# A change to a kernel

A Trainium2 kernel in Tile for eight cores. Each change is traced through the code before it is run; then its result is given, and at the end why.

## The inputs

From the reference program:

~~~python
D_MODEL = 2048
BATCH = 1
SEQ = 256
DEPTH = 1
CHUNK = 64
HEAD_DIM = 128
N_MIX_HEADS = D_MODEL // HEAD_DIM
SB_HEADS = N_MIX_HEADS // 2
RET_HEADS = N_MIX_HEADS - SB_HEADS
SB_WIDTH = SB_HEADS * HEAD_DIM
RET_WIDTH = RET_HEADS * HEAD_DIM
MIX_WIDTH = SB_WIDTH + RET_WIDTH
IN_WIDTH = 3 * SB_WIDTH + 4 * RET_WIDTH
Q_BLOCK = 128
ROPE_THETA = 10000.0
PEER_HEADS = 8
PEER_KEYS = 128
PEER_EXPERTS = PEER_KEYS * PEER_KEYS
PEER_KEY_DIM = 256
PEER_HALF = PEER_KEY_DIM // 2
PEER_TOPK = 16
PEER_TOKEN_BLOCK = 128
LN_EPS = 1e-5
NORM_EPS = 1e-6
DEEPNORM_ALPHA = (2.0 * DEPTH) ** 0.25
DEEPNORM_BETA = (8.0 * DEPTH) ** -0.25
kernel_name = 'hybrid_sb_retention_peer_block'
_drawn_inputs = setup_float32
def setup_float32(seed: int = 0) -> dict:
    key = jax.random.key(0)
    ks = jax.random.split(key, 14)
    f32 = jnp.float32
    def nrm(k, shape, scale):
        return scale * jax.random.normal(k, shape, f32)
    return {
        'x': jax.random.normal(ks[0], (BATCH, SEQ, D_MODEL), f32),
        'w_in': nrm(ks[1], (DEPTH, D_MODEL, IN_WIDTH), D_MODEL ** -0.5),
        'sb_norm_w': 1.0 + nrm(ks[2], (DEPTH, SB_WIDTH), 0.02),
        'ret_norm_w': 1.0 + nrm(ks[3], (DEPTH, RET_WIDTH), 0.02),
        'w_out': nrm(ks[4], (DEPTH, MIX_WIDTH, D_MODEL), DEEPNORM_BETA * MIX_WIDTH ** -0.5),
        'ln1_w': 1.0 + nrm(ks[5], (DEPTH, D_MODEL), 0.02),
        'ln1_b': nrm(ks[6], (DEPTH, D_MODEL), 0.02),
        'w_pq': nrm(ks[7], (DEPTH, D_MODEL, PEER_HEADS * PEER_KEY_DIM), D_MODEL ** -0.5),
        'sub_keys': nrm(ks[8], (DEPTH, PEER_HEADS, 2, PEER_KEYS, PEER_HALF), PEER_HALF ** -0.5),
        'expert_u': nrm(ks[9], (DEPTH, PEER_EXPERTS, D_MODEL), D_MODEL ** -0.5),
        'expert_v': nrm(ks[10], (DEPTH, PEER_EXPERTS, D_MODEL), DEEPNORM_BETA),
        'ln2_w': 1.0 + nrm(ks[11], (DEPTH, D_MODEL), 0.02),
        'ln2_b': nrm(ks[12], (DEPTH, D_MODEL), 0.02),
    }
def setup_float32(seed=0):
    import zlib
    import numpy as np
    out = dict(_drawn_inputs(seed))
    spreads = {}
    factors = {'ret_norm_w': 3.145, 'ln2_w': 8.46, 'ln2_b': 8.457, 'sb_norm_w': 2.842}
    for name, (base, spread) in spreads.items():
        noise = np.random.default_rng([zlib.crc32(name.encode()), seed]).standard_normal(out[name].shape)
        drawn = base * np.exp(spread * noise) if base else spread * noise
        out[name] = __import__('jax').numpy.asarray(drawn.astype(out[name].dtype))
    for name, factor in factors.items():
        out[name] = (out[name] * factor).astype(out[name].dtype)
    return out
def setup_inputs():
    return {k: jnp.asarray(v).astype(jnp.bfloat16) for k, v in setup_float32(0).items()}
~~~

## The kernel

This version passes the check below. Parts that the changes do not touch are left out, as marked.

~~~python
import math
from contextlib import ExitStack
import ml_dtypes
import numpy as np
import concourse.bass as bass
import concourse.tile as tile
from concourse import masks, mybir
BF = mybir.dt.bfloat16
F32 = mybir.dt.float32
U32 = mybir.dt.uint32
HF = mybir.dt.float16
ACT = mybir.ActivationFunctionType
OP = mybir.AluOpType
ALL = ("core_a", "core_b", "hbm")
GROUPS = [list(range(8))]
ALPHA = 2.0 ** 0.25
# ... lines 17 to 31 stand in the diff
    }
def _tables():
    inv = 10000.0 ** (-np.arange(0, 128, 2, dtype=np.float64) / 128)
    ang = np.arange(256)[None, :] * np.concatenate([inv, inv])[:, None]
    cs = np.concatenate([np.cos(ang), np.sin(ang)], 1)
    i = np.arange(256)
    dec = np.zeros((8, 128, 384))
    for h in range(8):
        lg = math.log1p(-(2.0 ** (-5.0 - h)))
        d = np.exp(lg * np.abs(i[:, None] - i[None, :])) * ((i[:, None] // 64) <= (i[None, :] // 64))
        dec[h, :, 0:256] = d[0:128]
        dec[h, :, 256:384] = d[128:256, 128:256]
    qs = np.ones((8, 128, 8))
    for c in range(8):
        for j in range(7):
            if (7 * c + j) // 8 in (0, 4):
                qs[c, :, j] = SCALE
    p = np.arange(128)
    tok = p // 8
    blk = (tok[:, None] == tok[None, :]) / 2048.0
    row = p % 8
    sel = (np.arange(8)[:, None] == row[None, :]).astype(np.float64)
    bf = ml_dtypes.bfloat16
    tab = np.zeros((8, 128, TABW), bf)
    tab[:, :, 0:512] = cs.astype(bf)
# ... lines 57 to 68 stand in the diff
    x = ins["x"][0]
    w_in = ins["w_in"][0].rearrange("(k p) c -> p k c", p=128)
    w_out = ins["w_out"][0].rearrange("(k p) c -> p k c", p=128)
    w_pq = ins["w_pq"][0].rearrange("(k p) c -> p k c", p=128)
    eu = ins["expert_u"][0].rearrange("(n p) d -> p n d", p=128)
    ev = ins["expert_v"][0].rearrange("(n p) d -> p n d", p=128)
    out = outs[0][0]
    V, S, G, P = nc.vector, nc.scalar, nc.gpsimd, nc.tensor
    C = es.enter_context(tc.sbuf_pool(name="consts", bufs=1))
    M = es.enter_context(tc.sbuf_pool(name="arena", bufs=1))
    PT = es.enter_context(tc.psum_pool(name="pt", bufs=2))
    PA = es.enter_context(tc.psum_pool(name="pa", bufs=6))
    def mm(o, l, r, start=False, stop=True):
        return P.matmul(o, lhsT=l, rhs=r, start=start, stop=stop, skip_group_check=True)
    def pa():
        return PA.tile([128, 512], F32, name="acc")
    def sync_after(ins_, other):
        tc.add_manual_dep(ins_.ins, other.ins.name, mybir.DependencyInfo(mybir.DependencyClass.Sync, mybir.DependencyReason.DATA), reason="gate")
    class Region:
        def __init__(self, lo, hi):
            self.cur, self.hi = lo * 1024, hi * 1024
        def tile(self, shape, dt, name):
            n = int(np.prod(shape[1:])) * (4 if dt in (F32, U32) else 2)
            n = (n + 31) // 32 * 32
            assert self.cur + n <= self.hi, (name, self.cur, n, self.hi)
            t_ = M.tile(shape, dt, name=name, offset=self.cur)
# ... lines 95 to 115 stand in the diff
    w2r = C.tile([128, 2, 256], F32, name="w2r")
    xres = C.tile([128, 2, 256], BF, name="xres")
    epsn = C.tile([128, 1], F32, name="epsn")
    epsl = C.tile([128, 1], F32, name="epsl")
    ebase = C.tile([128, 1], F32, name="ebase")
# ... lines 121 to 126 stand in the diff
    xT = Region(40, 48).tile([128, 16, 256], BF, "xT")
    wo = Region(48, 56).tile([128, 16, 256], BF, "wo")
    wp = Region(56, 64).tile([128, 16, 256], BF, "wp")
    uslot = [72, 104, 108] + [4 * i for i in range(8)] + [72] + [4 * i for i in range(4)]
    ust = [Region(o, o + 4) for o in uslot]
    masks.make_identity(nc, ident[:])
    V.tensor_copy(identh[:], ident[:])
    V.memset(epsn[:], NORM_EPS)
    V.memset(epsl[:], LN_EPS)
    V.memset(ebase[:], math.e)
    V.memset(ones8[:], 1.0)
    V.memset(o128[:], 1.0 / 128)
    V.memset(o2048[:], 1.0 / 2048)
    V.memset(negones[:], -1.0)
    V.tensor_scalar(cen[:], ident[:], -1.0 / 128, None, op0=OP.add)
    G.memset(trineg[:], -1.0)
    G.affine_select(out=trineg[:], in_=trineg[:], compare_op=OP.is_ge, fill=0.0, base=0, pattern=[[-1, 128]], channel_multiplier=1)
    G.memset(negmask[:], -30000.0)
    G.affine_select(out=negmask[:], in_=negmask[:], compare_op=OP.is_ge, fill=0.0, base=0, pattern=[[-1, 128]], channel_multiplier=1)
    G.memset(rot[:], 0.0)
    G.affine_select(out=rot[:], in_=rot[:], compare_op=OP.not_equal, fill=-1.0, base=-64, pattern=[[-1, 128]], channel_multiplier=1)
# ... lines 148 to 158 stand in the diff
    mcol = pid * 896
    xv = x.rearrange("(a p) d -> p a d", p=128)
    def load_x(a, b):
        nc.sync.dma_start(out=xs[:, :, a * 128 : b * 128], in_=xv[:, :, a * 128 : b * 128])
    def load_w(a, b):
        nc.sync.dma_start(out=win[:, a:b, :], in_=w_in[:, a:b, bass.ds(mcol, 896)])
    load_x(0, 2)
    load_w(0, 1)
    load_x(2, 4)
    load_w(1, 2)
    load_w(2, 4)
    load_x(4, 8)
    load_w(4, 6)
    load_w(6, 8)
# ... lines 173 to 182 stand in the diff
        d = nc.sync.dma_start(out=o, in_=i)
        if after is not None:
            sync_after(d, after)
        if len(bulk) >= depth:
            sync_after(d, bulk[-depth])
        bulk.append(d)
# ... lines 189 to 195 stand in the diff
            return V.tensor_copy(o, a)
        return S.copy(o, a)
    def warm(n):
        pt = pa()
        for j in range(n):
            mm(pt[:, 0:128], ident[:], ident[:], start=True)
    def x_chunk(a, b, eng):
        pt = PT.tile([128, 4, 2, 128], BF, name="tr")
        for k in range(a, b):
            for tt in range(2):
                P.transpose(pt[:, k - a, tt, :], xs[:, tt, k * 128 : (k + 1) * 128], ident[:])
        evac(eng, xT[:, a:b, :], pt[:, 0 : b - a].rearrange("p k a t -> p k (a t)"))
    pp = [pa() for _ in range(4)]
    def proj(ks, banks=range(4)):
        for k in ks:
            for i in [2 * b + h for b in banks for h in range(2)]:
                if i < 7 or k == 0:
                    mm(pp[i // 2][:, (i % 2) * 256 : (i % 2 + 1) * 256], win[:, k, (i % 7) * 128 : (i % 7 + 1) * 128], xT[:, k, :], start=(k == 0 and i % 2 == 0), stop=(k == 15))
    psj = Gt[:].bitcast(HF)
    V.memset(psj[:, 7, :], 0.0)
    V.memset(psj[:, 15, :], 0.0)
    warm(16)
    x_chunk(0, 2, 0)
# ... lines 219 to 227 stand in the diff
    proj(range(9, 12))
    def pj_evac(b, eng):
        for j in range(2 * b, min(2 * b + 2, 7)):
            src = pp[b][:, (j % 2) * 256 : (j % 2 + 1) * 256]
            if eng == 0:
                V.tensor_scalar(psj[:, j, :], src, qs[:, j : j + 1], None, op0=OP.mult)
            else:
                S.activation(psj[:, j, :], src, ACT.Copy, scale=qs[:, j : j + 1])
        n = min(2 * b + 2, 7)
        V.tensor_copy(psj[:, 8 + 2 * b : 8 + n, :], psj[:, 2 * b : n, :])
    for b in range(4):
        proj(range(12, 16), (b,))
        pj_evac(b, b % 2 if b < 3 else 0)
    Ap = Region(76, 104)
    Rp = Region(104, 115)
    Qp = Region(64, 72)
    snd = Ap.tile([128, 8, 256], HF, "snd")
    rcv = Ap.tile([128, 8, 256], HF, "rcv")
    pe_ = V.tensor_copy(snd[:], psj[:, bass.ds(pid, 8), :])
    class Block:
        def __init__(self, outs_):
            self.cm = tc.collective(replica_groups=GROUPS, shared_outs=outs_, sems=len(outs_))
            self.cc = self.cm.__enter__()
            self.i = 0
        def send(self, dst, src, **kw):
            sem = self.cc.sems[self.i]
            self.i += 1
            self.cc.remote_dma_broadcast_einops(dst, src, remote_sem=sem, **kw)
            return lambda: self.cc.wait_inc(sem, 16, acquire=[dst])
        def exch(self, dst, src, **kw):
            self.send(dst, src, **kw)()
        def close(self):
            self.cm.__exit__(None, None, None)
# ... lines 261 to 267 stand in the diff
        done = []
        for _ in range(n):
            u = next(units, None)
            if u is None:
                break
            i, hb = u
            if wide:
                pt = pa()[:].bitcast(BF).rearrange("p (j e) -> p j e", j=8)
            else:
                pt = PT.tile([128, 8, 128], BF, name="tr")[:]
            for j in range(8):
                k = hb * 8 + j
# ... lines 280 to 295 stand in the diff
    V.tensor_copy(skT[:], pk[:])
# ... lines 297 to 305 stand in the diff
    z = pa()
    mm(z[:, 0:256], part(1, 0, 128), part(0), start=True)
    mm(z[:, 256:384], part(1, 128, 256), part(0, 128, 256))
    mm(z[:, 0:128], ident[:], negmask[:])
    mm(z[:, 256:384], ident[:], negmask[:])
    pr = pa()
    for a in range(2):
        mm(pr[:, a * 256 : (a + 1) * 256], rot[:], part(3 + a), start=(a == 0))
    pv = pa()
    for kt in range(2):
        mm(pv[:, kt * 128 : (kt + 1) * 128], part(2, kt * 128, (kt + 1) * 128), ident[:], start=(kt == 0))
    for kt in range(2):
        mm(pv[:, 256 + kt * 128 : 256 + (kt + 1) * 128], part(5, kt * 128, (kt + 1) * 128), cen[:])
    warm(12)
    ab = Ap.tile([128, 384], F32, "ab")
    gs = Ap.tile([128, 256], F32, "gs")
    S.activation(ab[:], z[:, 0:384], ACT.Abs)
    S.activation(ab[:], ab[:], ACT.Exp, scale=-1.0)
    S.activation(ab[:], ab[:], ACT.Ln, bias=1.0)
    S.activation(gs[:], part(6), ACT.Exp, scale=-1.0)
    S.activation(gs[:], gs[:], ACT.Ln, bias=1.0)
    S.activation(gs[:], gs[:], ACT.Exp, scale=-1.0)
    r1 = Ap.tile([128, 2, 256], F32, "r1")
    r2 = Ap.tile([128, 2, 256], F32, "r2")
    rr = Ap.tile([128, 2, 256], HF, "rr")
    for a in range(2):
        V.tensor_tensor(r1[:, a, :], part(3 + a), cs[:, 0:256], op=OP.mult)
    V.tensor_tensor(r2[:], pr[:].rearrange("p (a t) -> p a t", a=2), cs[:, 256:512].unsqueeze(1).to_broadcast([128, 2, 256]), op=OP.mult)
    V.tensor_tensor(rr[:], r1[:], r2[:], op=OP.add)
    sp = Ap.tile([128, 384], HF, "sp")
    V.scalar_tensor_tensor(sp[:], z[:, 0:384], 0.0, ab[:], op0=OP.max, op1=OP.add)
    vv = Ap.tile([128, 512], HF, "vv")
    V.tensor_copy(vv[:], pv[:])
    ps = pa()
    mm(ps[:, 0:256], rr[:, 1, 0:128], rr[:, 0, :], start=True)
    mm(ps[:, 256:384], rr[:, 1, 128:256], rr[:, 0, 128:256])
    mm(z[:, 0:256], trineg[:], sp[:, 0:256])
    mm(z[:, 128:256], negones[:], sp[:, 256:384])
    mm(z[:, 256:384], trineg[:], sp[:, 256:384])
    warm(6)
    aT = Ap.tile([128, 384], HF, "aT")
    S.activation(aT[:], z[:, 0:384], ACT.Exp)
    sT = Ap.tile([128, 384], HF, "sT")
    V.tensor_tensor(sT[:], ps[:, 0:384], dec, op=OP.mult)
    pso, pro = pa(), pa()
    mm(pro[:, 0:256], vv[:, 256:384], sT[:, 0:256], start=True)
    mm(pro[:, 128:256], vv[:, 384:512], sT[:, 256:384])
    mm(pso[:, 0:256], vv[:, 0:128], aT[:, 0:256], start=True)
    mm(pso[:, 128:256], vv[:, 128:256], aT[:, 256:384])
    sq = Ap.tile([128, 512], BF, "sq")
    S.activation(sq[:, 256:512], pro[:, 0:256], ACT.Square)
    S.activation(sq[:, 0:256], pso[:, 0:256], ACT.Square)
    V.tensor_tensor(gs[:], part(6), gs[:], op=OP.mult)
    V.scalar_tensor_tensor(gs[:], gs[:], nw[:, 1:2], pro[:, 0:256], op0=OP.mult, op1=OP.mult)
    pn = [pa(), pa()]
    rs = Ap.tile([128, 512], F32, "rs")
    waits = []
    for h, dst in ((1, mxr), (0, mxs)):
        c = slice(h * 256, (h + 1) * 256)
        mm(pn[h][:, 0:256], o128[:], sq[:, c], start=True)
        S.activation(rs[:, c], pn[h][:, 0:256], ACT.Ln, bias=epsn[:])
        S.activation(rs[:, c], rs[:, c], ACT.Exp, scale=-0.5)
        if h:
            V.tensor_tensor(mixs[:, 1, :], gs[:], rs[:, c], op=OP.mult)
        else:
            g0 = V.scalar_tensor_tensor(mixs[:, 0, :], pso[:, 0:256], nw[:, 0:1], rs[:, c], op0=OP.mult, op1=OP.mult)
# ... lines 372 to 477 stand in the diff
    cand = Rp.tile([128, 2, 16, 16], F32, "cand")
    cand2 = Rp.tile([128, 2, 256], F32, "cand2")
    best = Rp.tile([128, 2, 16], F32, "best")
    pos = Rp.tile([128, 2, 16], U32, "pos")
    abu = Rp.tile([128, 2, 2, 16], U32, "abu")
    abf = Rp.tile([128, 2, 2, 16], BF, "abf")
    i16f = Rp.tile([128, 2, 2, 16], BF, "i16f")
    eq = Rp.tile([128, 2, 2, 16, 16], BF, "eq")
    gex = Rp.tile([128, 2, 16], F32, "gex")
    gsum = Rp.tile([128, 2, 2], F32, "gsum")
    pick = Rp.tile([128, 2, 3, 16], BF, "pick")
    iota16 = iota2[:, 0:32].rearrange("p (a b) -> p a b", b=2)[:, :, 0]
    for c in range(2):
        sc = [psc[c][:, tt * 128 : (tt + 1) * 128] for tt in range(2)]
        for tt in range(2):
            V.max(v16[:, tt, c, 0:8], sc[tt])
# ... lines 494 to 507 stand in the diff
    V.tensor_copy(i16f[:], i16[:])
    for tt in range(2):
        V.max(best[:, tt, 0:8], cf[tt])
    for tt in range(2):
        V.match_replace(cand2[:, tt, :], best[:, tt, 0:8], cf[tt], imm_value=-3e38)
    for tt in range(2):
        V.max(best[:, tt, 8:16], cand2[:, tt, :])
    for tt in range(2):
        V.tensor_scalar(gex[:, tt, :], best[:, tt, :], best[:, tt, 0:1], None, op0=OP.subtract)
        G.tensor_tensor(gex[:, tt, :], ebase[:].to_broadcast([128, 16]), gex[:, tt, :], op=OP.pow)
    for tt in range(2):
        V.max_index(pos[:, tt, 0:8], best[:, tt, 0:8], cf[tt])
        V.max_index(pos[:, tt, 8:16], best[:, tt, 8:16], cand2[:, tt, :])
    V.tensor_scalar(abu[:, :, 0, :], pos[:], 4, None, op0=OP.logical_shift_right)
    V.tensor_scalar(abu[:, :, 1, :], pos[:], 15, None, op0=OP.bitwise_and)
    V.tensor_copy(abf[:], abu[:])
    for tt in range(2):
        V.tensor_tensor(eq[:, tt], abf[:, tt].unsqueeze(3).to_broadcast([128, 2, 16, 16]), iota16.unsqueeze(1).unsqueeze(1).to_broadcast([128, 2, 16, 16]), op=OP.is_equal)
    for tt in range(2):
        V.tensor_tensor(eq[:, tt], eq[:, tt], i16f[:, tt].unsqueeze(2).to_broadcast([128, 2, 16, 16]), op=OP.mult)
    with nc.allow_low_precision("indices below 128 are exact"):
        for tt in range(2):
            V.tensor_reduce(pick[:, tt, 0:2, :], eq[:, tt], axis=mybir.AxisListType.X, op=OP.add)
# ... lines 531 to 540 stand in the diff
            P.transpose(ptk[:, tt, v, :], pick[:, tt, v, :], ident[:])
    psnd = Rp.tile([16, 8, 3, 32], BF, "psnd")
    for tt in range(2):
        V.tensor_copy(psnd[:, tt * 4 : (tt + 1) * 4], ptk[:, tt].rearrange("p v (s t) -> p s v t", s=4))
    exch(prcv[:].rearrange("p v t -> p (v t)"), psnd[:].rearrange("p s v t -> p (s v t)"), rearrange="R p (S f) -> S (R p) f")
    B1.close()
    fill(2, 1)
    u_tile(7)
    u_tile(8)
    Wp = Region(64, 96)
    O1 = Wp.tile([128, 16, 256], BF, "O1")
    O2 = Wp.tile([128, 16, 256], BF, "O2")
    Ws = Wp.tile([128, 128, 32], BF, "Ws")
    Wr = Wp.tile([128, 8, 16, 32], BF, "Wr")
    def r4(t_):
        return t_.rearrange("p a (i b) -> p a i b", b=2)
    def pk4(v):
        return prcv[:, v, :].rearrange("p (a b) -> p a b", b=2).unsqueeze(2).to_broadcast([128, 16, 128, 2])
    io4 = iota2[:].rearrange("p (i b) -> p i b", b=2).unsqueeze(1).to_broadcast([128, 16, 128, 2])
    B2 = Block([Wr[:].rearrange("p r i t -> p r (i t)")])
    W4 = [128, 4, 128, 2]
    io4 = iota2[:].rearrange("p (i b) -> p i b", b=2).unsqueeze(1).to_broadcast(W4)
    def w_group(g):
        a4 = slice(g * 4, g * 4 + 4)
        o1, o2 = r4(O1[:, a4, :]), r4(O2[:, a4, :])
        V.tensor_tensor(o1, io4, pk4(0)[:, a4], op=OP.is_equal)
        V.tensor_tensor(o2, io4, pk4(1)[:, a4], op=OP.is_equal)
        V.tensor_tensor(o2, o2, pk4(2)[:, a4], op=OP.mult)
        for hb in range(2):
            pw = pa()
            for s_ in range(4):
                t_ = hb * 4 + s_
                mm(pw[:, s_ * 128 : (s_ + 1) * 128], o2[:, t_ // 2, :, t_ % 2], o1[:, t_ // 2, :, t_ % 2], start=(s_ == 0))
            t0 = g * 8 + hb * 4
            S.copy(Ws[:, :, t0 : t0 + 4].rearrange("p i t -> p t i"), pw[:].rearrange("p (t i) -> p t i", t=4))
    for g in range(4):
        fill(2, 1)
        u_tile(9 + g)
        w_group(g)
    B2.exch(Wr[:].rearrange("p r i t -> p r (i t)"), Ws[:].rearrange("p i t -> p (i t)"), rearrange="R p (S f) -> S p R f")
    B2.close()
    for i in range(13, 16):
        fill(2, 1)
        u_tile(i)
    S.preload_act_table_set("natural_log_exp_and_others")
    for i in range(16):
        g_ = Gt[:, i, :].rearrange("p (r t) -> p r t", r=8)
        V.tensor_tensor(g_, g_, Wr[:, :, i, :], op=OP.mult)
    T = [Region(64 + 20 * tt, 84 + 20 * tt) for tt in range(2)]
    ob = [[T[tt].tile([128, 1024], BF, f"ob{tt}{h}") for h in range(2)] for tt in range(2)]
    orc = [[T[tt].tile([128, 8, 128], BF, f"orc{tt}{h}") for h in range(2)] for tt in range(2)]
    fg = [T[tt].tile([128, 8, 256], BF, f"fg{tt}") for tt in range(2)]
    B3 = Block([orc[0][0][:], orc[0][1][:], fg[0][:], orc[1][0][:], orc[1][1][:], fg[1][:]])
    def v_half(tt, h, mid=()):
        last = tt == 1 and h == 1
        ps_ = [pa() for _ in range(3 if last else 2)]
        def vm(i, c):
            vh = vt[i][:].rearrange("p (q h f) -> p h q f", q=8, h=2)[:, h]
            if last and c == 1:
                for d in range(2):
                    mm(ps_[1 + d][:, 0:256], Gt[:, i, tt * 128 : (tt + 1) * 128], vh[:, 4 + 2 * d : 6 + 2 * d, :], start=(i == 0), stop=(i == 15))
            else:
                mm(ps_[c][:], Gt[:, i, tt * 128 : (tt + 1) * 128], vh[:, 4 * c : 4 * c + 4, :], start=(i == 0), stop=(i == 15))
        for i in range(12 if last else 16):
            for c in range(2):
                vm(i, c)
            for at, f in mid:
                if at == i:
                    f()
        o = ob[tt][h]
        if last:
            for c in range(2):
                for i in range(12, 16):
                    vm(i, c)
            V.tensor_copy(o[:, 0:512], ps_[0][:])
            V.tensor_copy(o[:, 512:768], ps_[1][:, 0:256])
            S.copy(o[:, 768:1024], ps_[2][:, 0:256])
        else:
            for c in range(2):
                evac(c, o[:, c * 512 : (c + 1) * 512], ps_[c][:])
        B3.exch(orc[tt][h][:], o[:], rearrange="R (S t) (q f) -> S (t q) R f", sizes={"q": 8})
    ag, fo, fb, sm, pc, xa = ({}, {}, {}, {}, {}, {})
    def gather_sum(tt, h):
        hc = slice(h * 128, (h + 1) * 128)
# ... lines 625 to 629 left out
        if tt == 1 and h == 1:
            ps2 = pa()
            mm(ps2[:, 0:128], ident[:], xres[:, tt, hc], start=True, stop=False)
            for r in range(8):
                mm(ps2[:, 0:128], ident[:], orc[tt][h][:, r, :], stop=(r == 7))
            pc[tt, h] = ps2[:, 0:128]
        else:
            V.tensor_reduce(xa[tt][:, hc], orc[tt][h][:].rearrange("p r f -> p f r"), axis=mybir.AxisListType.X, op=OP.add)
            V.tensor_tensor(xa[tt][:, hc], xa[tt][:, hc], xres[:, tt, hc], op=OP.add)
            pc[tt, h] = xa[tt][:, hc]
        V.tensor_reduce(sm[tt, h][0][:, 0:1], pc[tt, h], axis=mybir.AxisListType.X, op=OP.add)
        S.activation(fo[tt][:, hc], pc[tt, h], ACT.Square, accum_out=sm[tt, h][1][:, 0:1])
    def apply(tt):
        pm = pa()
        for h in range(2):
            for w_ in range(2):
                mm(pm[:, w_ : w_ + 1], blk, sm[tt, h][w_][:, 0:1], start=(h == 0 and w_ == 0), stop=(h == 1))
        V.tensor_copy(ag[tt][:, 2:4], pm[:, 0:2])
        V.scalar_tensor_tensor(ag[tt][:, 1:2], ag[tt][:, 2:3], ag[tt][:, 2:3], ag[tt][:, 3:4], op0=OP.mult, op1=OP.subtract)
        S.activation(ag[tt][:, 1:2], ag[tt][:, 1:2], ACT.Ln, scale=-1.0, bias=epsl[:])
        S.activation(ag[tt][:, 1:2], ag[tt][:, 1:2], ACT.Exp, scale=-0.5)
        fb[tt] = T[tt].tile([128, 256], BF, f"fb{tt}")
        for h in range(2):
            hc = slice(h * 128, (h + 1) * 128)
            V.scalar_tensor_tensor(fo[tt][:, hc], pc[tt, h], ag[tt][:, 2:3], w2r[:, 0, hc], op0=OP.subtract, op1=OP.mult)
        V.scalar_tensor_tensor(fb[tt][:], fo[tt][:], ag[tt][:, 1:2], w2r[:, 1, :], op0=OP.mult, op1=OP.add)
        B3.exch(fg[tt][:], fb[tt][:], repeat="R p f -> S p R f")
# ... lines 657 to 666 left out
~~~

## The check

Each version is built for the chip and then run in the instruction-level simulator with its race detector on. The run must end, and the outputs must be finite and agree with the reference within bounds. A version can fail by a data race, a semaphore race, a deadlock, NaN or inf, wrong values, a read of memory that it has not written, or a refusal by the build. The simulator fills memory that was never written with NaN and refuses most reads of bytes that still belong to an earlier tile. Tile gives a tile its slot at its first write; tiles of one tag take their slots in the order in which the code first writes them, while other ready work may be reordered; a deadlock over slots is found when the kernel is built.

## Change 1, to the kernel above

~~~diff
--- before.py
+++ after.py
@@ -17,15 +17,13 @@
 SCALE = 128.0 ** -0.5
 LN_EPS = 1e-5
 NORM_EPS = 1e-6
-TABW = 1296
+TABW = 1280
 def input_shard_spec():
     return {
         "w_out": (None, None, ALL),
         "w_pq": (None, None, ALL),
         "sb_norm_w": (None, ALL),
         "ret_norm_w": (None, ALL),
-        "ln1_w": (None, ALL),
-        "ln1_b": (None, ALL),
         "sub_keys": (None, ALL, None, None, None),
         "expert_u": (None, ALL, None),
         "expert_v": (None, ALL, None),
@@ -57,12 +55,12 @@
     tab[:, :, 512:896] = dec.astype(bf)
     tab[:, :, 896:1152] = np.ascontiguousarray(blk.astype(np.float32)).view(bf)
     tab[:, 0:8, 1152:1280] = sel.astype(bf)
-    tab[:, :, 1280:1296] = np.ascontiguousarray(qs.astype(np.float32)).view(bf)
-    return tab.reshape(1024, TABW)
+    return tab.reshape(1024, TABW), qs.astype(np.float32).reshape(1024, 8)
 def kernel(tc, ins, outs):
     nc = tc.nc
     pid = nc.partition_id()
-    tab_d = nc.inline_tensor(_tables(), name="tables")
+    tab, qs = _tables()
+    tab_d = nc.inline_tensor(tab, name="tables"), nc.inline_tensor(qs, name="colscale")
     with ExitStack() as es:
         _build(tc, nc, pid, ins, outs, es, tab_d)
 def _build(tc, nc, pid, ins, outs, es, tab_d):
@@ -95,21 +93,22 @@
             self.cur += n
             return t_
     uT = C.tile([128, 16, 2048], BF, name="uT")
-    x1T = C.tile([128, 8, 2, 256], HF, name="x1T")
+    yT = [C.tile([128, 8, 258], HF, name=f"yT{j}") for j in range(2)]
     Gt = C.tile([128, 16, 256], BF, name="Gt")
     ident = C.tile([128, 128], BF, name="ident")
     identh = C.tile([128, 128], HF, name="identh")
     trineg = C.tile([128, 128], HF, name="trineg")
     negones = C.tile([128, 128], HF, name="negones")
     o128 = C.tile([128, 128], BF, name="o128")
-    o2048 = C.tile([128, 1], BF, name="o2048")
+    o2048 = C.tile([128, 1], HF, name="o2048")
     rot = C.tile([128, 128], BF, name="rot")
     negmask = C.tile([128, 128], BF, name="negmask")
     cen = C.tile([128, 128], BF, name="cen")
     iota2 = C.tile([128, 256], BF, name="iota2")
     tab = C.tile([128, TABW], BF, name="tab")
     cs, dec, sel = tab[:, 0:512], tab[:, 512:896], tab[0:8, 1152:1280]
-    blk, qs = tab[:, 896:1152].bitcast(F32), tab[:, 1280:1296].bitcast(F32)
+    blk = tab[:, 896:1152].bitcast(F32)
+    qs = C.tile([128, 8], F32, name="qs")
     nw = C.tile([128, 8], BF, name="nw")
     skn = C.tile([128, 2, 128], BF, name="skn")
     skT = C.tile([128, 2, 128], BF, name="skT")
@@ -121,6 +120,10 @@
     ones8 = C.tile([8, 128], F32, name="ones8")
     sts = C.tile([8, 512], F32, name="sts")
     prcv = C.tile([128, 3, 32], BF, name="prcv")
+    wb1 = C.tile([16, 2, 128], BF, name="wb1")
+    lnf = C.tile([128, 2, 16], F32, name="lnf")
+    nwn = C.tile([128, 16], F32, name="nwn")
+    wown = C.tile([128, 2], F32, name="wown")
     w2b = C.tile([8, 2, 256], BF, name="w2b")
     win = Region(0, 28).tile([128, 16, 896], BF, "win")
     xs = Region(32, 40).tile([128, 2, 2048], BF, "xs")
@@ -148,11 +151,12 @@
     G.affine_select(out=rot[:], in_=rot[:], compare_op=OP.not_equal, fill=1.0, base=64, pattern=[[-1, 128]], channel_multiplier=1)
     G.iota(iota2[:].rearrange("p (i b) -> p i b", b=2), pattern=[[1, 128], [0, 2]], base=0, channel_multiplier=0, allow_small_or_imprecise_dtypes=True)
     S.preload_act_table_set("natural_log_exp_and_others")
+    G.dma_start(out=qs[:], in_=tab_d[1][bass.ds(pid * 128, 128), :])
     G.dma_start(out=nw[:, 0:1], in_=ins["sb_norm_w"].rearrange("o p -> p o"))
     G.dma_start(out=nw[:, 1:2], in_=ins["ret_norm_w"].rearrange("o p -> p o"))
     G.dma_start(out=skn[:], in_=ins["sub_keys"][0, 0].rearrange("c k d -> k c d"))
-    G.dma_start(out=nw[:, 2:4], in_=ins["ln1_w"].rearrange("o (j p) -> p (o j)", p=128))
-    G.dma_start(out=nw[:, 4:6], in_=ins["ln1_b"].rearrange("o (j p) -> p (o j)", p=128))
+    for a, nm in enumerate(("ln1_w", "ln1_b")):
+        G.dma_start(out=wb1[:, a, :], in_=ins[nm][0].rearrange("(k p) -> k p", p=128))
     for a, nm in enumerate(("ln2_w", "ln2_b")):
         G.dma_start(out=w2b[:, a, :], in_=ins[nm][0].rearrange("(q f) -> q f", q=8))
     ms = es.enter_context(tc.manual_schedule(engines={mybir.EngineType.PE, mybir.EngineType.Activation, mybir.EngineType.DVE, mybir.EngineType.SP}))
@@ -173,10 +177,10 @@
     load_x(8, 12)
     load_w(8, 10)
     load_x(12, 16)
-    nc.sync.dma_start(out=tab[:], in_=tab_d[bass.ds(pid * 128, 128), :])
     load_w(10, 12)
     load_w(12, 14)
     load_w(14, 16)
+    nc.sync.dma_start(out=tab[:], in_=tab_d[0][bass.ds(pid * 128, 128), :])
     us = [None] * 16
     bulk = []
     def load(o, i, after=None, depth=99):
@@ -189,7 +193,7 @@
     def load_u(i, **kw):
         us[i] = ust[i].tile([128, 2048], BF, f"us{i}")
         load(us[i][:], eu[:, i, :], **kw)
-    for i in range(3):
+    for i in range(4):
         load_u(i)
     def evac(i, o, a):
         if i % 2 == 0:
@@ -219,9 +223,9 @@
     warm(3)
     x_chunk(2, 4, 1)
     warm(2)
-    proj(range(0, 2))
+    proj(range(0, 3))
     x_chunk(4, 8, 0)
-    proj(range(2, 6))
+    proj(range(3, 6))
     x_chunk(8, 12, 1)
     proj(range(6, 9))
     x_chunk(12, 16, 0)
@@ -261,7 +265,7 @@
     mxA = Region(64, 72)
     mxr = mxA.tile([128, 8, 256], HF, "mxr")
     mxs = mxA.tile([128, 8, 256], HF, "mxs")
-    B1 = Block([rcv[:], mxr[:], mxs[:], sts[:], x1T[:].rearrange("p r a t -> p r (a t)"), xres[:, 0, :], xres[:, 1, :], prcv[:].rearrange("p v t -> p (v t)")])
+    B1 = Block([rcv[:], mxr[:], mxs[:], sts[:], yT[0][:, :, 0:256], yT[1][:, :, 0:256], xres[:], prcv[:].rearrange("p v t -> p (v t)")])
     exch = B1.exch
     units = iter([(i, hb) for i in range(16) for hb in range(2)])
     def fill_pe(n, wide=False):
@@ -280,16 +284,17 @@
                 P.transpose(pt[:, j, :], us[i][:, k * 128 : (k + 1) * 128], ident[:])
             done.append((i, hb, pt))
         return done
+    gate = [None]
     def fill_ev(done, eng=None):
         for i, hb, pt in done:
-            evac(hb if eng is None else eng, uT[:, hb * 8 : (hb + 1) * 8, i * 128 : (i + 1) * 128], pt)
+            gate[0] = evac(hb if eng is None else eng, uT[:, hb * 8 : (hb + 1) * 8, i * 128 : (i + 1) * 128], pt)
     def fill(n, eng=None):
         for _ in range(n):
             fill_ev(fill_pe(1), eng)
     exch(rcv[:], snd[:], rearrange="R p S f -> S p R f")
-    load_u(3, after=pe_)
-    load(wo[:], w_out)
+    load(wo[:], w_out, after=pe_)
     load_u(4)
+    load_u(5)
     pk = PT.tile([128, 2, 128], BF, name="tr")
     for c in range(2):
         P.transpose(pk[:, c, :], skn[:, c, :], ident[:])
@@ -297,9 +302,16 @@
     pw2 = pa()
     mm(pw2[:], sel, w2b[:].rearrange("p a f -> p (a f)"), start=True)
     S.copy(w2r[:].rearrange("p a f -> p (a f)"), pw2[:])
-    nwf = C.tile([128, 2], F32, name="nwf")
-    S.copy(nwf[:], nw[:, 4:6])
-    fill(2)
+    pl = PT.tile([128, 2, 16], BF, name="tr")
+    for a in range(2):
+        P.transpose(pl[:, a, :], wb1[:, a, :], ident[0:16, 0:16])
+    S.copy(lnf[:], pl[:])
+    V.tensor_scalar(nwn[:], lnf[:, 0, :], -1.0, None, op0=OP.mult)
+    V.tensor_copy(wown[:], lnf[:, 0, bass.ds(pid * 2, 2)])
+    for j in range(2):
+        for a in range(2):
+            V.tensor_copy(yT[j][:, :, 256 + a], lnf[:, a, :].rearrange("p (r j) -> p r j", j=2)[:, :, j])
+    fill(3)
     def part(m, lo=0, hi=256):
         return rcv[:, bass.ds((pid + m + 1) // 8 + m, 1), lo:hi].rearrange("p a t -> p (a t)")
     mixs = Ap.tile([128, 2, 256], HF, "mixs")
@@ -372,106 +384,159 @@
         waits.append(B1.send(dst[:], mixs[:, h, :], repeat="R p f -> S p R f"))
     for w_ in waits:
         w_()
-    for i in range(5, 9):
-        load_u(i, after=g0 if i == 5 else None)
+    for i in range(6, 8):
+        load_u(i, after=g0 if i == 6 else None)
     held = fill_pe(2) + fill_pe(2, True)
     warm(12)
     Lp = Region(76, 96)
-    y = Lp.tile([128, 2, 256], F32, "y")
-    yb = Lp.tile([128, 2, 256], BF, "yb")
-    ysq = Lp.tile([128, 2, 256], BF, "ysq")
+    y = Lp.tile([128, 2, 256], HF, "y")
+    yw = Lp.tile([128, 2, 256], HF, "yw")
+    ysq = Lp.tile([128, 2, 256], HF, "ysq")
     py = [pa(), pa()]
     for j in range(2):
         for k in range(8):
             mm(py[j][:, 0:256], wo[:, k + 8, j * 128 : (j + 1) * 128], mxr[:, k, :], start=(k == 0), stop=False)
     for n_, u in enumerate(held):
         fill_ev([u], n_ % 2)
+    waits = []
     for j in range(2):
         for k in range(8):
             mm(py[j][:, 0:256], wo[:, k, j * 128 : (j + 1) * 128], mxs[:, k, :], stop=(k == 7))
         V.scalar_tensor_tensor(y[:, j, :], xT[:, bass.ds(pid * 2 + j, 1), :].rearrange("p a t -> p (a t)"), ALPHA, py[j][:, 0:256], op0=OP.mult, op1=OP.add)
         S.activation(ysq[:, j, :], y[:, j, :], ACT.Square)
-        V.tensor_copy(yb[:, j, :], y[:, j, :])
-    pst = pa()
+        V.tensor_scalar(yw[:, j, :], y[:, j, :], wown[:, j : j + 1], None, op0=OP.mult)
+        waits.append(B1.send(yT[j][:, :, 0:256], yw[:, j, :], repeat="R p f -> S p R f"))
+    pst = [pa(), pa()]
     for j in range(2):
-        mm(pst[0:1, 0:256], o2048[:], yb[:, j, :], start=(j == 0), stop=(j == 1))
-        mm(pst[0:1, 256:512], o2048[:], ysq[:, j, :], start=False, stop=(j == 1))
+        mm(pst[0][0:1, 0:256], o2048[:], y[:, j, :], start=(j == 0), stop=(j == 1))
+        mm(pst[1][0:1, 0:256], o2048[:], ysq[:, j, :], start=(j == 0), stop=(j == 1))
     st = Lp.tile([1, 512], F32, "st")
-    g1 = V.tensor_copy(st[:, 0:256], pst[0:1, 0:256])
-    S.copy(st[:, 256:512], pst[0:1, 256:512])
-    exch(sts[:], st[:], repeat="R p f -> S (R p) f")
-    for i in range(9, 12):
-        load_u(i, after=g1 if i == 9 else None)
-    fill(3, 0)
-    pst2 = pa()
-    mm(pst2[:, 0:256], ones8[:], sts[:, 0:256], start=True)
-    mm(pst2[:, 256:512], ones8[:], sts[:, 256:512])
-    held = fill_pe(2) + fill_pe(4, True)
-    m2 = Lp.tile([128, 256], F32, "m2")
-    S.activation(m2[:], pst2[:, 0:256], ACT.Square)
-    V.tensor_tensor(y[:], y[:], pst2[:, 0:256].unsqueeze(1).to_broadcast([128, 2, 256]), op=OP.subtract)
-    V.tensor_tensor(m2[:], pst2[:, 256:512], m2[:], op=OP.subtract)
-    S.activation(m2[:], m2[:], ACT.Ln, bias=epsl[:])
-    S.activation(m2[:], m2[:], ACT.Exp, scale=-0.5)
-    x1m = Lp.tile([128, 2, 256], HF, "x1m")
-    x1a = Lp.tile([128, 2, 256], BF, "x1a")
-    for j in range(2):
-        g2 = V.scalar_tensor_tensor(y[:, j, :], y[:, j, :], nw[:, 2 + j : 3 + j], m2[:], op0=OP.mult, op1=OP.mult)
-        if j == 0:
-            S.activation(x1m[:, j, :], y[:, j, :], ACT.Identity, bias=nwf[:, j : j + 1])
-        else:
-            V.tensor_scalar(x1m[:, j, :], y[:, j, :], nw[:, 4 + j : 5 + j], None, op0=OP.add)
-    exch(x1T[:].rearrange("p r a t -> p r (a t)"), x1m[:].rearrange("p a t -> p (a t)"), repeat="R p f -> S p R f")
-    load(wp[:], w_pq, after=g2)
-    for i in range(12, 16):
+    V.tensor_copy(st[:, 0:256], pst[0][0:1, 0:256])
+    S.copy(st[:, 256:512], pst[1][0:1, 0:256])
+    waits.append(B1.send(sts[:], st[:], repeat="R p f -> S (R p) f"))
+    for w_ in waits:
+        w_()
+    held = fill_pe(2)
+    for n_, u in enumerate(held):
+        fill_ev([u], n_ % 2)
+        if n_ == 0:
+            g1 = gate[0]
+    load(wp[:], w_pq, after=g1)
+    for i in range(8, 16):
         load_u(i)
-    for n_, u in enumerate(held):
-        fill_ev([u], (0, 1, 0, 1, 0, 0)[n_])
-    fill(2, 1)
-    for j in range(2):
-        V.tensor_scalar(x1a[:, j, :], y[:, j, :], nw[:, 4 + j : 5 + j], ALPHA, op0=OP.add, op1=OP.mult)
-    prs = pa()[:].bitcast(BF)[:, 0:512].rearrange("p (a b c) -> p a b c", a=2, b=2)
-    for tt in range(2):
-        for j in range(2):
-            P.transpose(prs[:, tt, j, :], x1a[:, j, tt * 128 : (tt + 1) * 128], ident[:])
-    x1n = Lp.tile([128, 2, 256], BF, "x1n")
-    S.copy(x1n[:], prs.rearrange("p a b c -> p a (b c)"))
-    for w_ in [B1.send(xres[:, tt, :], x1n[:, tt, :], rearrange="R (S t) f -> S (t R) f") for tt in range(2)]:
-        w_()
-    S.preload_act_table_set("gelu_and_others")
-    def u_tile(i):
-        ph = pa()
-        for k in range(16):
-            mm(ph[:, 0:256], uT[:, k, i * 128 : (i + 1) * 128], x1T[:, k // 2, k % 2, :], start=(k == 0), stop=(k == 15))
-        gel.append(S.activation(Gt[:, i, :], ph[:, 0:256], ACT.Gelu))
-        for v in VAT.get(i, ()):
-            load(vt[v][:], ev[:, v, :], after=gel[i - 2])
+    NR = 4
+    KO = list(range(0, 16, 2)) + list(range(1, 16, 2))
     gel, vt = [], []
     VSLOT = [8, 9, 10, 11, 12, 13, 14, 15, 4, 5, 6, 7, 0, 1, 2, 3]
     VAT = {3: (0, 1), 4: (2, 3), 5: (4, 5), 6: (6,), 7: (7,)} | {i: (i,) for i in range(8, 16)}
     for i in range(16):
         vt.append(M.tile([128, 2048], BF, name=f"v{i}", offset=4096 * VSLOT[i]))
-    for i in range(3):
-        u_tile(i)
+    def raw_mm(o, w_, ks):
+        for k in ks:
+            mm(o[:, 0:258], w_(k), yT[k % 2][:, k // 2, :], start=(k == KO[0]), stop=(k == KO[-1]))
+    def uw_(i):
+        return lambda k: uT[:, k, i * 128 : (i + 1) * 128]
+    wb = Lp.tile([128, 6, 2], F32, "wb")
+    tt_ = [Lp.tile([128, 256], F32, f"tt{i}") for i in range(3)]
+    mean = Lp.tile([128, 256], F32, "mean")
+    rstd = Lp.tile([128, 256], F32, "rstd")
+    def center(n, ps_):
+        V.tensor_copy(wb[:, n, :], ps_[:, 256:258])
+        t_ = tt_[n % 3]
+        V.scalar_tensor_tensor(t_[:], mean[:], wb[:, n, 0:1], ps_[:, 0:256], op0=OP.mult, op1=OP.subtract)
+        V.tensor_tensor(t_[:], t_[:], rstd[:], op=OP.mult)
+        return t_
+    def gelu(i, src, **kw):
+        gel.append(S.activation(Gt[:, i, :], src, ACT.Gelu, **kw))
+        for v in VAT.get(i, ()):
+            load(vt[v][:], ev[:, v, :], after=gel[i - 2])
+    def raw_gelu(i, ps_):
+        t_ = center(i, ps_)
+        gelu(i, t_[:], scale=-1.0, bias=wb[:, i, 1:2])
+    pr_ = [pa(), pa()]
+    for i in range(2):
+        raw_mm(pr_[i], uw_(i), KO[:8])
+    pst2 = [pa(), pa()]
+    for a in range(2):
+        mm(pst2[a][:, 0:256], ones8[:], sts[:, a * 256 : (a + 1) * 256], start=True)
+    for i in range(2):
+        raw_mm(pr_[i], uw_(i), KO[8:])
+    m2 = Lp.tile([128, 256], F32, "m2")
+    mr = Lp.tile([128, 256], HF, "mr")
+    rsh = Lp.tile([128, 256], HF, "rsh")
+    S.activation(m2[:], pst2[0][:, 0:256], ACT.Square)
+    V.tensor_copy(mean[:], pst2[0][:, 0:256])
+    V.tensor_tensor(m2[:], pst2[1][:, 0:256], m2[:], op=OP.subtract)
+    S.activation(m2[:], m2[:], ACT.Ln, bias=epsl[:])
+    S.activation(rstd[:], m2[:], ACT.Exp, scale=-0.5)
+    S.preload_act_table_set("gelu_and_others")
+    V.tensor_tensor(mr[:], mean[:], rstd[:], op=OP.mult)
+    V.tensor_copy(rsh[:], rstd[:])
+    Xp = Region(96, 104)
+    x1T = [Xp.tile([128, 8, 256], HF, f"x1T{j}") for j in range(2)]
+    At = [Lp.tile([128, 4, 256], HF, f"At{j}") for j in range(2)]
+    def norm_c(j, rs_):
+        for r in rs_:
+            k = 2 * r + j
+            if j == 0:
+                S.activation(x1T[j][:, r, :], mr[:], ACT.Identity, scale=nwn[:, k : k + 1], bias=lnf[:, 1, k : k + 1])
+            else:
+                G.tensor_scalar(x1T[j][:, r, :], mr[:], nwn[:, k : k + 1], lnf[:, 1, k : k + 1], op0=OP.mult, op1=OP.add)
+    def norm_a(j, h):
+        eng = G if j else V
+        q_ = slice(4 * h, 4 * h + 4)
+        eng.tensor_tensor(At[j][:], yT[j][:, q_, 0:256], rsh[:].unsqueeze(1).to_broadcast([128, 4, 256]), op=OP.mult)
+        eng.tensor_tensor(x1T[j][:, q_, :], x1T[j][:, q_, :], At[j][:], op=OP.add)
+    for h in range(2):
+        norm_c(1, range(4 * h, 4 * h + 4))
+        norm_a(1, h)
+    norm_c(0, range(0, 4))
+    raw_gelu(0, pr_[0])
+    raw_gelu(1, pr_[1])
     pq = [pa(), pa()]
     qh = Qp.tile([128, 2, 256], BF, "qh")
     ql = Qp.tile([128, 2, 256], BF, "ql")
     psc = [pa(), pa()]
-    def q_mm(j, ks):
-        for k in ks:
-            mm(pq[j][:, 0:256], wp[:, k, j * 128 : (j + 1) * 128], x1T[:, k // 2, k % 2, :], start=(k == 0), stop=(k == 15))
+    def wp_(j):
+        return lambda k: wp[:, k, j * 128 : (j + 1) * 128]
     def q_split(j):
-        S.copy(qh[:, j, :], pq[j][:, 0:256])
-        V.tensor_tensor(ql[:, j, :], pq[j][:, 0:256], qh[:, j, :], op=OP.subtract)
+        t_ = center(4 + j, pq[j])
+        V.tensor_scalar(t_[:], t_[:], -1.0, wb[:, 4 + j, 1:2], op0=OP.mult, op1=OP.add)
+        S.copy(qh[:, j, :], t_[:])
+        V.tensor_tensor(ql[:, j, :], t_[:], qh[:, j, :], op=OP.subtract)
     def scores(c):
         for tt in range(2):
             for i, s_ in enumerate((qh, ql)):
                 mm(psc[c][:, tt * 128 : (tt + 1) * 128], s_[:, c, tt * 128 : (tt + 1) * 128], skT[:, c, :], start=(tt == 0 and i == 0), stop=(i == 1))
-    q_mm(0, range(16))
+    raw_mm(pq[0], wp_(0), KO)
+    raw_mm(pq[1], wp_(1), KO)
     q_split(0)
-    q_mm(1, range(8))
+    q_split(1)
+    norm_a(0, 0)
+    norm_c(0, range(4, 8))
+    fill(2, 1)
     scores(0)
-    q_mm(1, range(8, 16))
+    scores(1)
+    def u_tile(i):
+        ph = pa()
+        if i < NR:
+            raw_mm(ph, uw_(i), KO)
+            raw_gelu(i, ph)
+        else:
+            for k in KO:
+                mm(ph[:, 0:256], uT[:, k, i * 128 : (i + 1) * 128], x1T[k % 2][:, k // 2, :], start=(k == KO[0]), stop=(k == KO[-1]))
+            gelu(i, ph[:, 0:256])
+    def residual():
+        x1a = Lp.tile([128, 2, 256], BF, "x1a")
+        for j in range(2):
+            V.tensor_scalar(x1a[:, j, :], x1T[j][:, bass.ds(pid, 1), :].rearrange("p a t -> p (a t)"), ALPHA, None, op0=OP.mult)
+        prs = PT.tile([128, 2, 2, 128], BF, name="tr")
+        for tt in range(2):
+            for j in range(2):
+                P.transpose(prs[:, tt, j, :], x1a[:, j, tt * 128 : (tt + 1) * 128], ident[:])
+        x1n = Lp.tile([128, 2, 256], BF, "x1n")
+        S.copy(x1n[:], prs[:].rearrange("p a b c -> p a (b c)"))
+        exch(xres[:], x1n[:], rearrange="R (S t) a f -> S (t R) a f")
     s1 = Qp.tile([128, 2, 2, 128], F32, "s1")
     v16 = Rp.tile([128, 2, 2, 16], F32, "v16")
     i16 = Rp.tile([128, 2, 2, 16], U32, "i16")
@@ -494,14 +559,15 @@
         for tt in range(2):
             V.match_replace(s1[:, tt, c, :], v16[:, tt, c, 0:8], sc[tt], imm_value=-3e38)
             V.max_index(i16[:, tt, c, 0:8], v16[:, tt, c, 0:8], sc[tt])
-        if c == 0:
-            q_split(1)
-            fill(2, 1)
-            scores(1)
         for tt in range(2):
             V.max(v16[:, tt, c, 8:16], s1[:, tt, c, :])
         for tt in range(2):
             V.max_index(i16[:, tt, c, 8:16], v16[:, tt, c, 8:16], s1[:, tt, c, :])
+        if c == 0:
+            norm_a(0, 1)
+            u_tile(2)
+            fill(2, 1)
+            u_tile(3)
     cf = [cand[:, tt].rearrange("p a b -> p (a b)") for tt in range(2)]
     for tt in range(2):
         V.tensor_tensor(cand[:, tt], v16[:, tt, 0, :].unsqueeze(2).to_broadcast([128, 16, 16]), v16[:, tt, 1, :].unsqueeze(1).to_broadcast([128, 16, 16]), op=OP.add)
@@ -531,10 +597,10 @@
     V.tensor_reduce(gsum[:, :, 0:1], gex[:], axis=mybir.AxisListType.X, op=OP.add)
     V.reciprocal(gsum[:, :, 1:2], gsum[:, :, 0:1])
     V.tensor_tensor(pick[:, :, 2, :], gex[:], gsum[:, :, 1:2].to_broadcast([128, 2, 16]), op=OP.mult)
-    u_tile(3)
     for i in range(4, 7):
         fill(2, 1)
         u_tile(i)
+    residual()
     ptk = PT.tile([16, 2, 3, 128], BF, name="tr")
     for tt in range(2):
         for v in range(3):
~~~

### Trace

1. Hunks in order.
 - TABW drops to 1280. The ln1 inputs are unsharded, and `qs` becomes its own inline tensor and SBUF tile.
 - `x1T` leaves the consts for `yT[0..1]` [128,8,258]; `o2048` becomes HF.
 - New const tiles: `wb1`, `lnf`, `nwn`, `wown`.
 - The `tab` load moves behind the last `load_w`. `load_u` starts with range(4) and the first `proj` takes k 0..2.
 - The B1 outs become rcv, mxr, mxs, sts, yT0, yT1, xres, prcv.
 - `fill_ev` records `gate`; `load_u(3, after=pe_)` goes, and `fill(2)` becomes `fill(3)`.
 - LN1 is rewritten: raw y is sent, there are raw matmuls with `center`, and `x1T` sits in Region(96,104).
 - `fill(3,0)`, the six-unit `held` and one `fill(2,1)` go; a two-unit `held` and a `fill(2,1)` before `scores(0)` come in. `load_u(8..15)` is issued at one place.
 - The c==0 branch and the `u_tile` calls move; `residual()` is added.

2. `qs`: `G.dma_start(out=qs[:], in_=tab_d[1][bass.ds(pid * 128, 128), :])` fills [128,8] F32 from a (1024,8) table. `pj_evac` reads columns 0..6. The writer precedes the reader under the same name.

3. ln1 constants: `wb1` [16,2,128] is transposed against `ident[0:16, 0:16]` into [128,2,16], which `S.copy` moves to `lnf`. `nwn`, `wown` and columns 256 and 257 of `yT` derive from it. The remote send covers only 0:256, so every column that `raw_mm` reads (0:258) has a writer.

4. Algebra: `yw` is y·w. `center` gives (mean·Σwu − raw)·rstd, and the Gelu with scale −1 and bias column 257 gives (raw − mean·Σwu)·rstd + Σbu. That is the normalised product. `norm_c` gives b − mean·rstd·w and `norm_a` adds y·w·rstd, also right. `residual` takes r = pid for j 0 and 1, i.e. k = 2·pid + j, this core's columns.

5. Semaphores: `Block.send` takes `self.cc.sems[self.i]` in call order. The calls are rcv, mxr, mxs, yT0, yT1, sts, xres, prcv: eight for eight. Each wait uses its own semaphore, so the differing order of the outs list costs nothing.

6. Does `load_u(3)` overwrite live weights? `uslot` = [72,104,108], then 0,4,...,28 for indices 3..10, then 72 for 11, then 0,4,8,12 for 12..15. us3 lies at 0..4 KiB inside `win` (0..28). Its write is coded before `proj` reads `win`, so its slot waits until `win` is released. Every `load_w` and the `tab` load are ahead of it on SP, and `proj` needs nothing behind it. The wait delays SP and ends.

7. The same pattern must be counted for the rest. Units are (i, hb), two per us tile, so us_i is units 2i and 2i+1. Counts in the new code:
 - `fill(3)`: 0..2.
 - `fill_pe(2) + fill_pe(2, True)`: 3..6.
 - `held = fill_pe(2)`: 7, 8.
 - `fill(2, 1)` before `scores(0)`: 9, 10.
 - The c==0 branch: 11, 12.
 - `for i in range(4, 7)`: 13..18.
 - After `B1.close()`: 19, 20.
 - `w_group` loop: g=0 takes 21, 22; g=1 takes 23, 24; g=2 takes 25, 26; g=3 takes 27, 28.
 - Last loop: 29..31, then the iterator is empty.

 u_tile(9) at g=0 needs 18, 19; u_tile(12) at g=3 needs 24, 25; u_tile(15) needs 30, 31. `uT` is always written in time.

8. Do the bulk loads close a cycle on SP? At `load_u(8..15)` units 0..8 have been coded. us12 at 0 follows us3 (6, 7, read). us13 at 4 follows us4 and waits for unit 9. us14 waits for 10 and 11, us15 for 12 and 13. None of those PE transposes needs us13 or later, so SP stalls and resumes.

9. Which later tile covers us11, at 72..76 KiB? `Wp = Region(64, 96)`: `O1` is 16·256·2 = 8192 bytes, 64..72 KiB. `O2` is the same size, 72..80 KiB, so `O2` covers all of us11. The first write to `O2` is in `w_group(0)`: `V.tensor_tensor(o2, io4, pk4(1)[:, a4], op=OP.is_equal)`. The slot is claimed for the whole tile at that write.

10. Has us11 been read by then? Its units are 22 and 23. g=0 runs `fill(2, 1)` (21, 22), `u_tile(9)`, then `w_group(0)`. Unit 23 is the first of `fill(2, 1)` at g=1. So the `O2` write on DVE waits for us11's release, hence for the PE transposes of unit 23. On PE those stand behind `mm(pw[...], o2[...], o1[...])` of `w_group(0)`, which need `o2`. `tc.manual_schedule` names PE and DVE, so neither order is rearranged. The chain is closed: O2 write → us11 release → unit 23 → `w_group(0)` matmuls → O2 write.

11. Cross-check with the earlier count: `fill(2)` 0,1; held 2..5; `fill(3, 0)` 6..8; held six 9..14; `fill(2, 1)` 15,16; c==0 17,18; three passes 19..24. Units 22 and 23 were read in the u_tile(6) pass, before `O2`. The new code removed six units of earlier filling on balance, which opens the gap.

12. Remaining places, briefly. `x1T` takes 2·4096 bytes, 96..104 KiB, clear of `Wp`. PSUM: `pr_`, `pst2` and `pq` take six `acc` slots; `psc` reuses those of `pst2`. GpSimd's new compute operands are all SBUF tiles, none in PSUM, which the Trainium skill's PSUM page denies to that engine.

13. The LN1 rewrite holds up in algebra and semaphores. The forecast rests on step 10: the cycle between `O2` and us11 is fixed by program order on PE and DVE, and holds on every schedule. It should be found as a slot deadlock when the kernel is built, before any value is computed.

Verdict before the run: it deadlocks (chance of passing: 4 in 100).

### Result

The version deadlocked.

~~~text
concourse.bass_interp.DeadlockException: Deadlock detected!
Tile O2_1222 (needed by I-1267, InstTensorTensor from kernel.py::633) is waiting for a slot of tag 'offset=73728 bytes=8192 bufs=1 align_bytes=32' of pool 'arena' (bufs=1); live tiles on the bytes of that tag's free slots: us11_698.
If tiles on the same bytes must be live at the same time, give one of them other bytes, for example with offset= or a larger ring window.
Core 0, ins I-1268, InstTensorTensor from kernel.py::634 deadlocked waiting for instruction I-1267, InstTensorTensor from kernel.py::633 to complete in instruction I-1268
Core 0, ins I-1270, InstMatmult from kernel.py::80 deadlocked waiting for instruction I-1268, InstTensorTensor from kernel.py::634 to complete in instruction I-1270
Core 0, ins I-1271, InstMatmult from kernel.py::80 deadlocked waiting for instruction I-1268, InstTensorTensor from kernel.py::634 to complete in instruction I-1271
Core 0, ins I-1271, InstMatmult from kernel.py::80 deadlocked waiting for instruction I-1270, InstMatmult from kernel.py::80 to start in instruction I-1271
Core 0, ins I-1272, InstMatmult from kernel.py::80 deadlocked waiting for instruction I-1271, InstMatmult from kernel.py::80 to start in instruction I-1272
Core 0, ins I-1273, InstMatmult from kernel.py::80 deadlocked waiting for instruction I-1270, I
~~~

## Trying a fix

Step 10 found it: I-1267 (line 633) first-writes `O2` at offset 73728, 72 KiB, over us11_698, while unit 23 is coded after `w_group(0)`. I-1268 and the matmuls from I-1270 follow; the message is cut there. One more unit is needed before `w_group(0)`.

~~~diff
--- before.py
+++ after.py
@@ -611,5 +611,5 @@
     exch(prcv[:].rearrange("p v t -> p (v t)"), psnd[:].rearrange("p s v t -> p (s v t)"), rearrange="R p (S f) -> S (R p) f")
     B1.close()
-    fill(2, 1)
+    fill(3, 1)
     u_tile(7)
     u_tile(8)
~~~

The patched call takes units 19 to 21, and the g=0 call takes 22 and 23, so both reads of us11 precede the first write of `O2`. Later calls take 24 to 31 and then find the iterator empty, which `fill` allows. No bytes or PSUM tiles are added, and the load of us11 waits only for us0. What remains is a race or a numerical error in the LN1 rewrite that the build deadlock hid. Chance of passing: 85 in 100.

The patched version passed the check.

The run confirms that with unit 23 read before `w_group(0)` the build finishes and the check passes; the patched version was not run on a chip. The patch cures the fault and keeps the LN1 rewrite. It gives up one unit of later filling: the i=14 pass now finds none. Taking three units at g=0 would close the same gap, not run.

"the load of us11 waits only for us0" is false: its slot does, but on SP the load also stands behind `load(wp[:], w_pq, after=g1)`.

## Why change 1 failed

The rule that decides the case: a tile placed by offset takes its bytes only after the last use of the tile written there earlier, and Tile keeps those first writes in program order. If that last use stands, on an engine whose order `tc.manual_schedule` fixes, behind work that needs the new tile, no schedule exists.

The overlap of `O2` and `us11` was already in the passing kernel. There 29 units, 0 to 28, were coded before `w_group(0)`, so `us11` had been drained; the change left 23.

On a chip. The build stops while the instructions are being ordered, so no program exists and nothing reaches a chip.

The trace in hindsight. The forecast was right, for the right cause. Step 10 decided it, with the counts of step 7 and the bytes of step 9.

Step 11 is false in one detail: "Units 22 and 23 were read in the u_tile(6) pass". The three passes took 19 and 20, 21 and 22, 23 and 24, so unit 22 fell in the `u_tile(5)` pass. Its net loss of six units recounts correctly.

The trace named no second fault. The pass of the patched version, which keeps the rewritten LN1, bears out steps 4 and 5 for the check. It contradicts nothing in step 12, but it does not show which `acc` slots `psc` takes.

To carry over. When a change reduces or delays work that drains staged tiles, recount which unit is the last reader of each tile, and check that, where `tc.manual_schedule` fixes its engine's order, it precedes on that engine whatever waits for the next tile on those bytes.
